# A change to a kernel

A Trainium2 kernel in raw Bass. Each change is traced through the code before it is run; then its result is given, and at the end why.

## The inputs

From the reference program:

~~~python
D_MODEL = 1024
BATCH = 1
SEQ = 256
DEPTH = 2
FOX_HEADS = 8
FOX_HEAD_DIM = 64
FOX_W = FOX_HEADS * FOX_HEAD_DIM
FORGET_BIAS_MEAN = 3.0
FORGET_W_SCALE = 0.1
RET_HEADS = 8
RET_QK_DIM = 64
RET_V_DIM = 128
RET_QK_W = RET_HEADS * RET_QK_DIM
RET_V_W = RET_HEADS * RET_V_DIM
RET_CHUNK = 128
MLA_HEADS = 8
MLA_Q_RANK = 384
MLA_KV_RANK = 256
MLA_NOPE_DIM = 64
MLA_ROPE_DIM = 32
MLA_V_DIM = 64
MLA_QK_DIM = MLA_NOPE_DIM + MLA_ROPE_DIM
MLA_V_W = MLA_HEADS * MLA_V_DIM
N_BRANCHES = 3
Q_BLOCK = 128
ROPE_THETA = 10000.0
RMS_EPS = 1e-6
D_FF = 3584
N_EXPERTS = 8
TOP_K = 2
N_DENSE = (DEPTH + 1) // 2
N_MOE = DEPTH // 2
IN_SPLITS = (FOX_W, FOX_W, FOX_W, FOX_HEADS,
             RET_QK_W, RET_QK_W, RET_V_W, RET_V_W,
             MLA_Q_RANK, MLA_KV_RANK, MLA_ROPE_DIM,
             N_BRANCHES * D_MODEL)
D_IN = 3 * FOX_W + FOX_HEADS + 2 * RET_QK_W + 2 * RET_V_W + MLA_Q_RANK + MLA_KV_RANK + MLA_ROPE_DIM + N_BRANCHES * D_MODEL
~~~

The reference program's inputs, by name, type and shape:

~~~text
x: float32 [1, 256, 1024]
norm_mix_w: float32 [2, 1024]
w_in: float32 [2, 1024, 8360]
fox_f_bias: float32 [2, 8]
ret_gn_w: float32 [2, 1024]
mla_q_norm_w: float32 [2, 384]
mla_kv_norm_w: float32 [2, 256]
mla_w_uq: float32 [2, 384, 768]
mla_w_uk: float32 [2, 256, 512]
mla_w_uv: float32 [2, 256, 512]
w_br_fox: float32 [2, 512, 1024]
w_br_ret: float32 [2, 1024, 1024]
w_br_mla: float32 [2, 512, 1024]
w_out: float32 [2, 1024, 1024]
norm_ffn_w: float32 [2, 1024]
dense_w_gate: float32 [1, 1024, 3584]
dense_w_up: float32 [1, 1024, 3584]
dense_w_down: float32 [1, 3584, 1024]
moe_w_router: float32 [1, 1024, 8]
moe_w_gate: float32 [1, 8, 1024, 3584]
moe_w_up: float32 [1, 8, 1024, 3584]
moe_w_down: float32 [1, 8, 3584, 1024]
final_norm_w: float32 [1024]
~~~

## The kernel

This version passes the check below. Parts that the changes do not touch are left out, as marked.

~~~python
from contextlib import ExitStack
import numpy as np
import concourse.bass as bass
from concourse import mybir
F32 = mybir.dt.float32
F32R = mybir.dt.float32r
BF16 = mybir.dt.bfloat16
I32 = mybir.dt.int32
ALU = mybir.AluOpType
ACT = mybir.ActivationFunctionType
AX = mybir.AxisListType
P = 128
D = 1024
SEQ = 256
DEPTH = 2
HEADS = 8
FOX_D = 64
RET_K, RET_V = 64, 128
# ... lines 19 to 23 left out
EPS = 1e-6
THETA = 10000.0
NB = SEQ // P
KC = D // P
MASKED = -1e30
CUM_PARTS = 3
CUM_ROWS = 32 * CUM_PARTS
WIDTHS = dict(fq=512, fk=512, fv=512, ff=8, rq=512, rk=512, rv=1024, rg=1024,
              cq=Q_RANK, ckv=KV_RANK, kr=ROPE, gl=3 * D)
START = {}
_at = 0
for _name, _w in WIDTHS.items():
    START[_name] = _at
    _at += _w
D_IN = _at
CONST_PARTS = dict(ident=P, causal=2 * P, cum=2 * P, decay=HEADS * 2 * P, ret_cos=NB * RET_K,
                   ret_sin=NB * RET_K, mla_cos=NB * ROPE, mla_sin=NB * ROPE, iota=P,
                   before=N_EXPERTS * N_EXPERTS)
CONST_AT = {}
_at = 0
for _name, _w in CONST_PARTS.items():
    CONST_AT[_name] = _at
    _at += _w
N_CONST = _at
FIRST_CONST = CONST_AT["decay"]
N_PARAM = DEPTH * KC + DEPTH * (Q_RANK + KV_RANK) // P
PARAM_AT = dict(gn=0, qn=DEPTH * KC, kvn=DEPTH * KC + DEPTH * Q_RANK // P)
def shape_constants():
    c = np.zeros((P, N_CONST), np.float32)
    def put(name, a):
        c[:, CONST_AT[name]:CONST_AT[name] + CONST_PARTS[name]] = a.reshape(P, -1)
    i = np.arange(P)
    put("ident", np.eye(P, dtype=np.float32))
    put("causal", np.concatenate([np.zeros((P, P)), np.where(i[None] <= i[:, None], 0.0, MASKED)], 1))
    put("cum", (i[:, None] <= np.arange(2 * P)[None]).astype(np.float32))
    gamma = 1.0 - 2.0 ** (-5.0 - np.arange(HEADS, dtype=np.float64))
    gap = np.arange(2 * P)[None] - i[:, None]
    decay = np.where(gap[:, None] >= 0, np.exp(np.maximum(gap, 0)[:, None] * np.log(gamma)[None, :, None]), 0.0)
    put("decay", decay * RET_K ** -0.5)
    for name, d in (("ret", RET_K), ("mla", ROPE)):
        inv = np.float32(THETA) ** (-np.arange(0, d, 2, dtype=np.float32) / np.float32(d))
        ang = (np.arange(SEQ, dtype=np.float32)[:, None] * inv.astype(np.float32)[None]).astype(np.float32)
        cos, sin = np.cos(ang), np.sin(ang)
        put(name + "_cos", np.concatenate([cos, cos], 1).reshape(NB, P, d).transpose(1, 0, 2))
        put(name + "_sin", np.concatenate([-sin, sin], 1).reshape(NB, P, d).transpose(1, 0, 2))
    put("iota", np.broadcast_to(i[None], (P, P)))
    e = np.arange(N_EXPERTS)
    put("before", np.broadcast_to((e[None, :] < e[:, None]).astype(np.float32), (P, N_EXPERTS, N_EXPERTS)))
    return c
GCOLS = 2048
MIX_RING = 4
DENSE_RING = 6
EXPERT_RING = 7
PAIR_RING = 3
AHEAD = 2
FT = 512
N_FT = D_FF // FT
DENSE_STEP = 6
N_DENSE_TURNS = D_FF // 256 // 2
EXPERT_G = 6 * N_FT
def mixer_plan():
    steps = []
    def project(tile, n, sides=()):
        sides = list(sides)
        for j in range(n):
            steps.append(("granule", tile, j, j == n - 1))
            if sides:
                for s in sides.pop(0):
                    steps.append(("side",) + s)
    def side(what, k=0):
        steps.append(("side", what, k))
    def turn(tile):
        steps.append(("turn", tile))
    side("norm_mix")
    project("fq", 2)
    project("ff", 1)
    project("cq", 2)
    project("ckvkr", 2)
    side("forget")
    project("fk", 2)
# ... lines 104 to 143 stand in the diff
    steps.append(("granule", "ret1", 1, True))
    steps.append(("granule", "out0", 0, False))
    turn("mergedT1")
    steps.append(("granule", "out1", 0, False))
    steps.append(("granule", "out0", 1, True))
    steps.append(("granule", "out1", 1, True))
    side("norm_ffn")
    return steps
PLAN = mixer_plan()
TAKEN_BY_ACT_ALONE = ("rg0", "rg1", "gate")
TAKEN_BY_DVE_ALONE = ("fox", "ret", "mla")
TAKEN_BY_THE_NORM = ("out",)
def takers(tile):
    if tile.startswith(TAKEN_BY_ACT_ALONE):
        return 1, 0
    if tile[:-1] in TAKEN_BY_THE_NORM:
        return 0, 0
    if tile[:-1] in TAKEN_BY_DVE_ALONE:
        return 0, 1
    return 1, 1
class Tiles:
    def __init__(self):
        self.bank, self.before, self.act, self.dve = {}, {}, {}, {}
        last, alternate, a, d = {}, 0, 0, 0
        for layer in range(DEPTH):
            for step in PLAN:
                if step[0] == "side":
                    continue
                key = layer, step[1]
                if step[0] == "turn" or step[2] == 0:
                    if step[1] in ("mergedT0", "mergedT1"):
                        self.bank[key], self.before[key] = 4 + 2 * int(step[1][-1]), None
                    else:
                        bank = 2 * (alternate % 2)
                        alternate += 1
                        self.bank[key], self.before[key] = bank, last.get(bank)
                        last[bank] = key
                if step[0] == "turn" or step[3]:
                    by_act, by_dve = takers(step[1])
                    a, d = a + by_act, d + by_dve
                    self.act[key], self.dve[key] = a, d
TILES = Tiles()
def numbered(keys_of):
    number = {}
    for layer in range(DEPTH):
        for step in PLAN:
            for key in keys_of(step):
                number[(layer,) + key] = len(number)
    return number
def scores_in(step):
    if step[0] == "side" and (step[1], step[2] < (16 if step[1] == "softmax" else HEADS)) in (
            ("softmax", True), ("retention", True)):
        yield step[1:]
def right_in(step):
    if step[1] == "cumulate":
        yield "cumulate", 0
    elif step[1] == "softmax" and 1 <= step[2] < 17 or step[1] == "retention" and step[2]:
        yield step[1], step[2] - 1
USE_OF_6 = numbered(scores_in)
USE_OF_7 = numbered(right_in)
TURNS = numbered(lambda step: [step[1:]] if step[0] == "turn" else [])
WIDE_SPLITS = numbered(lambda step: [step[1:]] if step[0] == "turn" and step[1][:-1] in (
    "oretT", "mergedT") else [])
def use_of_6(layer, what, k):
    return USE_OF_6[layer, what, k]
def use_of_7(layer, what, k):
    return USE_OF_7[layer, what, k]
def turn_count(layer, tile):
    return TURNS[layer, tile] + 1
def gate_slot(tile):
    branch, half = int(tile[4]), int(tile[5])
    return (branch + 3 * half) % 5
N_PARTS = 4
MISC_USES = N_PARTS + 1 + N_FT
MISC_ACT = 1 + N_FT
MISC_DVE = N_PARTS + N_FT
def misc_taken(u, E, half):
    a = max(u - N_PARTS + 1, 0)
    d = u + 1 if u < N_PARTS else u
    return E * MISC_ACT + (1 + a), E * MISC_DVE + (1 + max(d, 0) + N_PARTS * half)
# ... lines 224 to 231 left out
        self.slot, self.loads, self.before = [], [], []
# ... lines 233 to 240 left out
            else:
                s = (g - G_MOE) % EXPERT_RING
            loads[s] += 1
            self.slot.append(s)
            self.loads.append(loads[s])
            self.before.append(last[s])
            last[s] = g
STREAM = Stream()
def expert_order():
    order = []
    for i in range(N_FT + 1):
        if i < N_FT:
            order += [("gate", i, 0), ("gate", i, 1), ("up", i, 0), ("up", i, 1)]
        if i > 0:
            order += [("down", i - 1, 0), ("down", i - 1, 1)]
    return order
EXPERT_ORDER = expert_order()
def build(nc, x, norm_mix_w, w_in, fox_f_bias, ret_gn_w, mla_q_norm_w, mla_kv_norm_w, mla_w_uq,
          mla_w_uk, mla_w_uv, w_br_fox, w_br_ret, w_br_mla, w_out, norm_ffn_w, dense_w_gate,
          dense_w_up, dense_w_down, moe_w_router, moe_w_gate, moe_w_up, moe_w_down, final_norm_w,
          consts, out):
    ctx = ExitStack()
    def sb(name, shape, dtype=F32):
        return ctx.enter_context(nc.sbuf_tensor(name, shape, dtype))
    def sem(name):
        return ctx.enter_context(nc.semaphore(name))
    with ctx:
        x_sb = sb("x_sb", [P, NB, D])
        cst = sb("cst", [P, N_CONST])
        param_T = sb("param_T", [P, N_PARAM])
        hT_hi = sb("hT_hi", [P, KC, SEQ], F32R)
        hT_lo = sb("hT_lo", [P, KC, SEQ], F32R)
        raw_low = sb("raw_low", [P, MIX_RING, GCOLS])
        w_hi = sb("w_hi", [P, PAIR_RING, GCOLS], F32R)
        w_lo = sb("w_lo", [P, PAIR_RING, GCOLS], F32R)
        pick_head = sb("pick_head", [CUM_ROWS, HEADS], BF16)
        forget_bias = sb("forget_bias", [P, DEPTH, HEADS])
        router_raw = sb("router_raw", [P, KC, N_EXPERTS])
        router_w = sb("router_w", [P, KC, 2, N_EXPERTS], F32R)
        cum_01 = sb("cum_01", [P, 2 * P], F32R)
        stat = sb("stat", [P, 64])
        eps_col = sb("eps_col", [P, 1])
        zeros = sb("zeros", [P, P], F32R)
        table_loaded = sb("table_loaded", [P, 1])
        ARENA = 83 * 1024
        arena = sb("arena", [P, ARENA // 4])
        base = nc.sbuf_base - ARENA
        used = {}
        def at(region, offset, name, shape, dtype=F32):
            size = 4 * int(np.prod(shape[1:]))
            used[region] = max(used.get(region, 0), offset + size)
            start = dict(A=0, B=16384, C=28672, D=40960, R=57344, E=65536, X=0)[region]
            assert start + offset + size <= ARENA, (name, start + offset + size)
            return nc.alloc_sbuf_tensor_at(name, shape, dtype, offset=base + start + offset)
        K = 1024
        cq = at("A", 0, "cq", [P, NB, Q_RANK])
        ckvkr = at("A", 3 * K, "ckvkr", [P, NB, KV_RANK + ROPE])
        cqT_hi = at("A", 5632, "cqT_hi", [P, Q_RANK // P, SEQ], F32R)
        cqT_lo = at("A", 5632 + 3 * K, "cqT_lo", [P, Q_RANK // P, SEQ], F32R)
        ckvT_hi = at("A", 5632 + 6 * K, "ckvT_hi", [P, KV_RANK // P, SEQ], F32R)
        ckvT_lo = at("A", 5632 + 8 * K, "ckvT_lo", [P, KV_RANK // P, SEQ], F32R)
        omlaT_hi = at("A", 0, "omlaT_hi", [P, 4, SEQ], F32R)
        omlaT_lo = at("A", 4 * K, "omlaT_lo", [P, 4, SEQ], F32R)
        mergedT_hi = at("A", 0, "mergedT_hi", [P, KC, SEQ], F32R)
        mergedT_lo = at("A", 8 * K, "mergedT_lo", [P, KC, SEQ], F32R)
        mv = at("A", 12 * K, "mv", [P, NB, 512])
        o_ret = at("A", 8 * K, "o_ret", [P, NB, D])
        fqT = at("B", 0, "fqT", [P, 4, SEQ])
        fkT = at("B", 4 * K, "fkT", [P, 4, SEQ])
        fv = at("B", 8 * K, "fv", [P, NB, 512])
        rg = at("B", 0, "rg", [P, NB, D])
        mq = at("C", 0, "mq", [P, NB, HEADS, QK])
        mk = at("C", 6 * K, "mk", [P, NB, HEADS, QK])
        rv = at("C", 0, "rv", [P, NB, D])
        merged = [at("B", 8 * K, "merged0", [P, NB, 512]), at("C", 8 * K, "merged1", [P, NB, 512])]
        mqT = at("D", 0, "mqT", [P, HEADS, SEQ])
        mkT = at("D", 8 * K, "mkT", [P, HEADS, SEQ])
        gates = [at("D", 4 * K * i, f"gates{i}", [P, NB, 512]) for i in range(4)]
        normed = at("D", 0, "normed", [P, NB, D])
        norm_row = at("D", 8 * K, "norm_row", [P, D])
# ... lines 321 to 328 stand in the diff
        rq = at("R", 0, "rq", [P, NB, HEADS, RET_K])
        rk = at("R", 4 * K, "rk", [P, NB, HEADS, RET_K])
        mixed = at("R", 0, "mixed", [P, NB, 512])
        rqT = at("E", 0, "rqT", [P, 4, SEQ])
        rkT = at("E", 4 * K, "rkT", [P, 4, SEQ])
        ofoxT_hi = at("E", 8 * K, "ofoxT_hi", [P, 4, SEQ], F32R)
        ofoxT_lo = at("E", 12 * K, "ofoxT_lo", [P, 4, SEQ], F32R)
        prob = at("E", 16 * K, "prob", [P, 2, 384])
        forget = sb("forget", [P, 4, NB, HEADS])
        bn = sb("bn", [P, HEADS, NB, 6])
        ret_stat = sb("ret_stat", [P, NB, HEADS, 2])
        ret_dev = sb("ret_dev", [P, NB, HEADS])
        prob_T = sb("prob_T", [P, 2, 384])
        raw_high = at("X", ARENA - 4 * GCOLS * 2, "raw_high", [P, DENSE_RING - MIX_RING, GCOLS])
        d_silu = at("X", 0, "d_silu", [P, 2, 512])
        d_act = at("X", 4 * K, "d_act", [P, 2, 512])
        d_act_hi = at("X", 8 * K, "d_act_hi", [P, 2, 512], F32R)
        d_act_lo = at("X", 12 * K, "d_act_lo", [P, 2, 512], F32R)
        h_hi = at("X", 8 * K, "h_hi", [P, NB, D], F32R)
        h_lo = at("X", 16 * K, "h_lo", [P, NB, D], F32R)
        chosen_01 = at("X", 24 * K, "chosen_01", [P, NB, N_EXPERTS], F32R)
        logits_T = at("X", 25 * K, "logits_T", [2 * N_EXPERTS, SEQ])
        route = sb("route", [P, 2 * N_EXPERTS + 1, 4])
        onehot = at("X", 28 * K, "onehot", [P, NB, P], F32R)
        onehot_T = at("X", 29 * K, "onehot_T", [P, SEQ], F32R)
        xg_hi = at("X", 30 * K, "xg_hi", [P, KC, P], F32R)
        xg_lo = at("X", 34 * K, "xg_lo", [P, KC, P], F32R)
        e_silu = at("X", 38 * K, "e_silu", [P, 2, FT])
        e_act = at("X", 42 * K, "e_act", [P, 2, FT])
        e_actT_hi = at("X", 46 * K, "e_actT_hi", [P, 2, 4, P], F32R)
        e_actT_lo = at("X", 50 * K, "e_actT_lo", [P, 2, 4, P], F32R)
        y_hi = at("X", 54 * K, "y_hi", [P, D], F32R)
        y_lo = at("X", 58 * K, "y_lo", [P, D], F32R)
        assert 62 * K <= ARENA - 4 * GCOLS * 2
        rt = at("X", 54 * K, "rt", [P, 5, NB, N_EXPERTS])
        pairs = at("X", 55 * K, "pairs", [P, 2, NB, N_EXPERTS, N_EXPERTS])
        final_row = at("X", 0, "final_row", [P, D])
        result = at("X", 8 * K, "result", [P, NB, D])
        final_scratch = at("X", 16 * K, "final_scratch", [P, NB, D])
        ranks_next = sb("ranks_next", [P, NB])
        weights_here = sb("weights_here", [P, NB])
        most = sb("most", [P, 1], I32)
        ps = ctx.enter_context(nc.psum_tensor("ps", [P, 8, 512], F32))
        consts_in, tables_in, params_in, small_in, final_row_in, final_in = (sem(n) for n in (
            "consts_in", "tables_in", "params_in", "small_in", "final_row_in", "final_in"))
        norm_row_in = sem("norm_row_in")
        x_in = [sem(f"x_in{b}") for b in range(NB)]
        raw_in = [sem(f"raw_in{i}") for i in range(EXPERT_RING)]
        hi_split, lo_split = sem("hi_split"), sem("lo_split")
        granule_used = sem("granule_used")
        act_step, dve_step = sem("act_step"), sem("dve_step")
        params_turned, params_ready = sem("params_turned"), sem("params_ready")
        zeroed = sem("zeroed")
        router_hi_ready, router_lo_ready = sem("router_hi_ready"), sem("router_lo_ready")
        tile_act, tile_dve = sem("tile_act"), sem("tile_dve")
        turned_ready = sem("turned_ready")
        source_ready = sem("source_ready")
        first_bank_hi = sem("first_bank_hi")
        inverse_ready = sem("inverse_ready")
        x_block, normed_ready = sem("x_block"), sem("normed_ready")
        out_block0, d_block0 = sem("out_block0"), sem("d_block0")
        normed_turned, norm_hi, norm_lo = sem("normed_turned"), sem("norm_hi"), sem("norm_lo")
        deviation = sem("deviation")
        logits_abs, log_terms, forget_ready = sem("logits_abs"), sem("log_terms"), sem("forget_ready")
        scores_ready, scores_taken = sem("scores_ready"), sem("scores_taken")
        row_max_ready, prob_exp, prob_ready = sem("row_max_ready"), sem("prob_exp"), sem("prob_ready")
        right_ready, right_act, neg_cum_ready = sem("right_ready"), sem("right_act"), sem("neg_cum_ready")
        heads_ready, heads_act, heads_dve = sem("heads_ready"), sem("heads_act"), sem("heads_dve")
        final_sq = sem("final_sq")
        ranks_copied, weights_copied = sem("ranks_copied"), sem("weights_copied")
        ret_var_ready, ret_dev_ready = sem("ret_var_ready"), sem("ret_dev_ready")
        h_hi_ready, h_lo_ready = sem("h_hi_ready"), sem("h_lo_ready")
        d_opened, d_silu_ready, d_act_ready = sem("d_opened"), sem("d_silu_ready"), sem("d_act_ready")
        d_hi_ready, d_lo_ready = sem("d_hi_ready"), sem("d_lo_ready")
        logits_copied, logits_turned, counts_ready = sem("logits_copied"), sem("logits_turned"), sem("counts_ready")
        logits_ready, logit_max_ready, logit_exp = sem("logits_ready"), sem("logit_max_ready"), sem("logit_exp")
        chosen_ready, ranks_ready, route_ready = sem("chosen_ready"), sem("ranks_ready"), sem("route_ready")
        onehot_ready, gathered, xg_hi_ready, xg_lo_ready = (sem(n) for n in (
            "onehot_ready", "gathered", "xg_hi_ready", "xg_lo_ready"))
        e_silu_ready, e_act_ready = sem("e_silu_ready"), sem("e_act_ready")
# ... lines 409 to 431 left out
        def mixer_granule(layer, tile, j):
# ... lines 433 to 437 left out
            if tile in ("fv", "rq", "rk"):
# ... lines 439 to 445 left out
            if tile.startswith("gate"):
                return pick(w, 4 * j, 4, START["gl"] + D * int(tile[4]) + 512 * int(tile[5]), 512)
# ... lines 448 to 453 left out
            w = dict(fox=w_br_fox, ret=w_br_ret, mla=w_br_mla, out=w_out)[tile[:-1]][layer]
# ... lines 455 to 462 left out
        def dense_granule(p, turn):
# ... lines 464 to 468 left out
            return 2, D, dense_w_down[0, bass.ds(r0, 256), :].rearrange("(k p) c -> p k c", p=P)
        def expert_granule(p, e):
            what, i, half = EXPERT_ORDER[p]
            if what == "down":
                rows = slice(FT * i + 256 * half, FT * i + 256 * (half + 1))
                return 2, D, moe_w_down[0, e, rows, :].rearrange("(k p) c -> p k c", p=P)
# ... lines 475 to 485 left out
        def operand(tile):
# ... lines 487 to 493 left out
            if tile[:-1] == "ret":
# ... lines 495 to 500 left out
        def token_dst(tile, b):
# ... lines 502 to 507 left out
            if tile in ("rq", "rk"):
                return (rq if tile == "rq" else rk)[:, b].rearrange("p h d -> p (h d)"), 512
            buffer = dict(cq=cq, ckvkr=ckvkr, fv=fv, uv=mv)[tile]
            return buffer[:, b], buffer.shape[2]
        def turn_sources(tile):
# ... lines 513 to 515 left out
            else:
# ... lines 517 to 520 left out
                else:
                    src, first, n = dict(cqT=(cq, 0, 3), ckvT=(ckvkr, 0, 2), rqT=(rq, 0, 4), rkT=(rk, 0, 4))[tile]
                by_token = (lambda b: src[:, b].rearrange("p h d -> p (h d)")) if src in (rq, rk) else (lambda b: src[:, b])
# ... lines 524 to 635 left out
        def _(pe):
# ... lines 637 to 702 left out
            def turn(layer, tile):
                banks_free(layer, tile)
                if tile[:-1] == "mergedT":
                    tile_done(layer, "ret" + tile[-1])
# ... lines 707 to 712 left out
            def scores(layer, k):
# ... lines 714 to 723 left out
                for b in range(NB):
# ... lines 725 to 727 left out
                    if fox:
# ... lines 729 to 731 left out
                        mm(dst, cum_parts[:, queries], pick_h.broadcast_to([CUM_ROWS, keys]), start=False, stop=False)
                        i = mm(dst, pick_h.broadcast_to([CUM_ROWS, P]), neg_parts[:, 0:keys], start=False, stop=True)
# ... lines 734 to 765 left out
            def retention_scores(layer, r):
                pe.wait_ge(scores_taken, use_of_6(layer, "retention", r))
# ... lines 768 to 774 left out
            def retention_values(layer, r):
                pe.wait_ge(scores_taken, use_of_6(layer, "retention", r) + 1)
                pe.wait_ge(right_act, use_of_7(layer, "retention", r))
                if r == 0:
                    tile_done(layer, "rv1")
# ... lines 780 to 795 left out
            def side(layer, what, k):
# ... lines 797 to 813 left out
                elif what == "retention":
# ... lines 815 to 836 left out
            def dense_turn(turn_no, last):
                g0 = turn_no * DENSE_STEP
                for p in range(DENSE_STEP):
# ... lines 840 to 852 left out
                    else:
                        pe.wait_ge(d_hi_ready, turn_no * 2 + i2 + 1)
                        pe.wait_ge(d_lo_ready, turn_no * 2 + i2 + 1)
                        wh, wl = w_parts(g, D)
# ... lines 857 to 919 left out
            def expert(E, half):
# ... lines 921 to 927 left out
                for p, (what, i, part) in enumerate(EXPERT_ORDER):
# ... lines 929 to 940 left out
                    if what == "down":
                        wh, wl = w_parts(g, D)
# ... lines 943 to 982 left out
        def _(act):
# ... lines 984 to 1010 left out
            def take(layer, tile, g):
# ... lines 1012 to 1021 left out
                elif tile in ("rg0", "rg1"):
# ... lines 1023 to 1051 left out
            def norm(layer, what):
                n = norm_number(layer, what)
                table_of(ACT.Sqrt)
                for b in range(NB):
# ... lines 1056 to 1062 left out
                    af(stat[:, 16 + b:17 + b], stat[:, b:b + 1], ACT.Sqrt, bias=eps_col[:], scale=1.0 / D).then_inc(deviation, 1)
# ... lines 1064 to 1078 left out
            def side(layer, what, k):
# ... lines 1080 to 1092 left out
                elif what == "cumulate":
# ... lines 1094 to 1099 left out
                    af(cum_parts[:], ps[0:CUM_ROWS, 7, 0:SEQ], ACT.Copy).then_inc(right_act, 1)
# ... lines 1101 to 1115 left out
                elif what == "retention" and k:
                    act.wait_ge(right_ready, use_of_7(layer, "retention", k - 1) + 1)
                    af(o_ret[:, :, RET_V * (k - 1):RET_V * k], ps[:, 7, 0:SEQ].rearrange("p (b e) -> p b e", b=NB),
                       ACT.Copy).then_inc(right_act, 1)
                elif what == "ret_norm":
# ... lines 1121 to 1214 left out
            af(stat[:, 16:16 + NB], stat[:, 0:NB], ACT.Sqrt, bias=eps_col[:], scale=1.0 / D).then_inc(deviation, 1)
# ... lines 1216 to 1218 left out
        def _(dve):
# ... lines 1220 to 1238 left out
            def take(layer, tile, g):
# ... lines 1240 to 1250 left out
                elif tile[:-1] in ("fox", "ret", "mla"):
                    branch, half = ("fox", "ret", "mla").index(tile[:-1]), int(tile[-1])
# ... lines 1253 to 1337 left out
            def side(layer, what, k):
# ... lines 1339 to 1362 left out
                elif what == "cumulate":
# ... lines 1364 to 1371 left out
                    for i in range(1, CUM_PARTS):
                        rows = slice(32 * i, 32 * (i + 1))
                        then(v.tensor_tensor(cum_rest[rows], ps[rows, 7, 0:SEQ], cum_parts[rows], ALU.subtract))
                        then(v.tensor_copy(cum_parts[rows], cum_rest[rows]))
                    then(v.tensor_tensor(cum_parts[rows], cum_rest[rows], cum_parts[rows], ALU.subtract))
                    v.tensor_scalar(neg_parts[:], cum_parts[:], -1.0, None, ALU.mult).then_inc(neg_cum_ready, 1)
# ... lines 1378 to 1386 left out
                elif what in ("ret_rope_q", "ret_rope_k"):
                    t = rq if what[-1] == "q" else rk
# ... lines 1389 to 1420 left out
                elif what == "retention":
                    if k < HEADS:
                        use = use_of_6(layer, "retention", k)
# ... lines 1424 to 1427 left out
                    if k:
                        r = k - 1
                        dve.wait_ge(right_act, use_of_7(layer, "retention", r) + 1)
# ... lines 1431 to 1436 left out
                elif what == "ret_norm":
# ... lines 1438 to 1445 left out
                    tile_act_done(layer, "rg1")
# ... lines 1447 to 1605 left out
def kernel(**inputs):
# ... lines 1607 to 1619 left out
    out = nc.dram_tensor("out_0_dram", (1, SEQ, D), _mybir.dt.float32, kind="ExternalOutput").ap()
# ... lines 1621 to 1623 left out
~~~

## The check

Each version is built for the chip and then run in the instruction-level simulator with its race detector on. The run must end, and the outputs must be finite and agree with the reference within bounds. A version can fail by a data race, a semaphore race, a deadlock, NaN or inf, wrong values, a read of memory that it has not written, or a refusal by the build. The simulator fills memory that was never written with NaN and refuses most reads of bytes that still belong to an earlier tile. The race detector takes semaphore waits and drains, with what follows from them, as order. Queue order serves between TensorE's matmuls and transposes, except in the row-tile case below; on another engine it does not order a compute instruction's write after an earlier compute instruction's read, whatever the distance. It also counts as data races, when nothing orders them, two engines on one PSUM bank and 32-partition quadrant, reads included; two matmuls from different row tiles of one tiling mode into one bank and quadrant; and two Pool instructions in which different Q7 cores both read or both write the same 16 partitions, the cores being counted from each operand's start partition. A wait on an engine's compute instruction covers its earlier compute instructions. Most reads of SBUF or PSUM bytes last written under another tensor's name are refused, padding included.

## Change 1, to the kernel above

~~~diff
--- before.py
+++ after.py
@@ -104,40 +104,40 @@
     side("latent_norm")
     project("fv", 2)
     side("cumulate")
+    project("rq", 2)
     turn("cqT")
     turn("ckvT")
     sm = lambda k: ("softmax", k)
+    ret = lambda k: ("retention", k)
     project("uq0", 1, [[sm(0)]])
     project("uq1", 1, [[sm(1)]])
     side("mla_rope_q")
     project("uk", 1, [[sm(2)]])
     side("mla_make_k")
     project("uv", 1, [[sm(3)]])
-    project("rq", 2, [[sm(4)], [sm(5)]])
     side("ret_rope_q")
-    project("rk", 2, [[sm(6)], [sm(7)]])
+    project("rk", 2, [[sm(4)], [sm(5)]])
     for t in ("mqT0", "mqT1", "mkT0", "mkT1"):
         turn(t)
     side("ret_rope_k")
-    project("rv0", 2, [[sm(8)], [sm(9)]])
-    project("rv1", 2, [[sm(10)], [sm(11)]])
+    project("rv0", 2, [[sm(6)], [sm(7)]])
+    project("rv1", 2, [[sm(8)], [sm(9)]])
     turn("rqT")
-    project("rg0", 2, [[sm(12)], [sm(13)]])
+    project("rg0", 2, [[sm(10)], [sm(11)]])
     turn("rkT")
-    project("rg1", 2, [[sm(14)], [sm(15)]])
-    ret = lambda k: ("retention", k)
-    project("gate00", 2, [[sm(16), ret(0)], [sm(17), ret(1)]])
-    project("gate10", 2, [[ret(2)], [ret(3)]])
-    project("gate20", 2, [[ret(4)], [ret(5)]])
-    project("fox0", 1, [[ret(6)]])
-    project("mla0", 1, [[ret(7)]])
-    project("gate01", 2, [[ret(8)], [("ret_norm", 0)]])
-    project("gate11", 2)
-    project("gate21", 2)
+    project("rg1", 2, [[sm(12)], [sm(13)]])
+    project("gate00", 2, [[sm(14)], [sm(15)]])
+    project("gate10", 2, [[sm(16)], [sm(17), ret(0)]])
+    project("gate20", 2, [[ret(1)], [ret(2)]])
+    project("fox0", 1, [[ret(3)]])
+    project("mla0", 1, [[ret(4)]])
+    project("gate01", 2, [[ret(5)], [ret(6)]])
+    project("gate11", 2, [[ret(7)], [ret(8)]])
+    project("gate21", 2, [[("ret_norm", 0)]])
+    project("fox1", 1)
     turn("oretT0")
-    project("fox1", 1)
+    project("mla1", 1)
     turn("oretT1")
-    project("mla1", 1)
     project("ret0", 2)
     steps.append(("granule", "ret1", 0, False))
     turn("mergedT0")
@@ -321,8 +321,8 @@
         gates.append(at("R", 4 * K, "gates4", [P, NB, 512]))
         turned = at("E", 0, "turned", [P, NB, HEADS, RET_K])
         log_f = at("D", 4 * K, "log_f", [P, NB, P])
-        cum_parts = at("D", 5 * K, "cum_parts", [CUM_ROWS, SEQ], BF16)
-        neg_parts = at("D", 6 * K, "neg_parts", [CUM_ROWS, SEQ], BF16)
+        cum_parts = sb("cum_parts", [CUM_ROWS, SEQ], BF16)
+        neg_parts = sb("neg_parts", [CUM_ROWS, SEQ], BF16)
         cum_rest = at("D", 7 * K, "cum_rest", [CUM_ROWS, SEQ])
         latent_scratch = at("C", 0, "latent_scratch", [P, 2 * NB, Q_RANK])
         params = at("C", 0, "params", [N_PARAM, P])
~~~

### Trace

1. The diff, in order.
 - Plan, `rq`: its two granules move ahead of `turn("cqT")`. It touches R+0..4K, a bank pair and the tile counts.
 - Softmax steps: sm(4) to sm(17) move to later tiles (`rk` carries 4,5; `rv0` 6,7; `rv1` 8,9; `rg0` 10,11; `rg1` 12,13; `gate00` 14,15; `gate10` 16,17).
 - Retention and tail: ret(0) follows sm(17) and ret(8) falls in `gate11`. `ret_norm` falls in `gate21`, `fox1` precedes `turn("oretT0")`, and `mla1` precedes `turn("oretT1")`.
 - Storage: `cum_parts` and `neg_parts` leave D+5K and D+6K for their own `sb` tensors.

2. Storage space. Each new tensor is 256 bf16 = 512 bytes a partition, so 1024 more.
 - x_sb 8192, cst 3264·4 = 13056, param_T 104, hT pair 16384, raw_low 32768, w pair 49152: 119656.
 - pick_head 16, forget_bias 64, router_raw 256, router_w 512, cum_01 1024, stat 256, eps_col 4, zeros 512, table_loaded 4: 122304.
 - arena 84992: 207296.
 - forget 256, bn 384, ret_stat 128, ret_dev 64, prob_T 3072, route 272, three small ones 20: 211492.
 - With the change: 212516. The Trainium skill's SBUF page gives about 208 KiB usable, which is 212992. Rounding each small tensor up to 32 bytes adds 188, giving 212704. It fits, narrowly. `base` is computed just after the arena, so later `sb` calls do not move the arena names.

3. Is the new `cum_parts` written before it is read? `af(cum_parts[:], ps[0:CUM_ROWS, 7, 0:SEQ], ACT.Copy)` fills all 96 rows. The loop then rewrites rows 32..63 and 64..95, and `neg_parts[:]` is written whole before `neg_cum_ready`. The operands keep start partitions 0, 32 and 64 and bf16. All bytes are written under their own names.

4. Why the move matters: mqT is D+0..8K, which contained D+5K and D+6K. In the new plan the mqT turns follow sm(5), while sm(6) and sm(7) are still forget-attention heads reading `cum_parts`. At the old address these would have been overwritten; at the new one they survive. `log_f` (D+4K) and `cum_rest` (D+7K) serve the forget and cumulate sides, both ahead of the turns. No conflict remains in D here.

5. Does a gate land on mqT or mkT while an MLA head still needs it?
 - `project` appends the granule before its side, so gate00's second granule closes the tile and ACT takes it before sm(15).
 - gate_slot("gate00") = 0, so the write covers D+0..4K. A head of mqT takes 256·4 = 1 KiB, so that is heads 0..3, scored by sm(8)..sm(11) if heads follow k in order.
 - sm(14) and sm(15) want heads 6 and 7, at D+6K..8K. These are untouched, as is mkT at D+8K..16K.
 - gate10 is slot 1, D+4K..8K. It closes after sm(16), whose score range `step[2] < 16` is already over. The last head's scores precede it in PE program order, and ACT's take follows PE work on that tile. The skill's TensorE page says matmuls complete in program order, so a wait on the gate's matmul covers earlier score reads.
 - gate20 (slot 2, D+8K) and gate01 (slot 3, D+12K) come later still.
 The overlap is confined to heads already scored.

6. Region B: `rg` covers fqT and fkT (B+0..8K). The last fox scores are sm(7), after rv0's second granule. rg0 is taken after sm(10). `fv` at B+8K is last read by head 7's value product at sm(9), while merged0 is first written by fox0 after ret(2). Both are clear.

7. Region C: `rv` overlays mq and mk. The four mqT and mkT turns stand before rv0, as PE steps. merged1 at C+8K..12K does not meet rv at C+0..8K. Clear.

8. Region A: mv is A+12K..16K and o_ret is A+8K..16K. The write `o_ret[:, :, RET_V * (k - 1):RET_V * k]` starts at ret(1). The last mv read is head 15's value product at sm(17). The order is sm(16), sm(17), ret(0), ret(1), and ACT waits `right_ready` of a later matmul. Ordered.

9. Regions R and E. rq is written earlier, at R+0..4K. The other R names are rk at +4K, mixed and gates4; the earlier layer's mixed and gates4 were consumed before its merge. Layer 0's dense scratch reaches 16K and raw_high starts at 67K, outside R at 56K..64K. rqT and rkT (E+0..8K) are turned after ret_rope_k, so `turned` is no longer wanted. Mixed overwrites rq at mla0, after turn rqT. Clear.

10. Counters. `Tiles`, `numbered(scores_in)`, `numbered(right_in)` and `TURNS` walk PLAN, so bank predecessors and counts follow the new order.
 - Bank 6 uses: softmax 0..15 get 0..15, ret(0)..ret(7) get 16..23 in layer 0.
 - Bank 7: cumulate 0, softmax rights 1..16 (sm(1)..sm(16)), retention rights 17..24.
 - The relative order of latent_norm, mla_rope_q, mla_make_k, ret_rope_q, ret_rope_k and ret_norm is unchanged, so a sequential source count keeps its meaning. `WIDE_SPLITS` still meets oretT0, oretT1, mergedT0, mergedT1.

11. Could a wait point forward?
 - ret(0) needs the rq and rk turns, and ret(1) needs rv1: all earlier.
 - ret_norm waits for rg1 and retention 7: rg1 is earlier, ret(8) lies in gate11.
 - fox0 needs gate00 and the fox heads, complete by sm(17). mla0 needs gate20, which is earlier. fox1 needs gate01, mla1 needs gate21, ret1 needs gate11: all earlier.
 - gate21 reuses slot 0 after fox0, which consumed gate00. DVE has fox0 earlier in its plan; the ACT wait itself is in left-out lines.
 No cycle appears.

12. The tail. oretT's destination is in left-out lines. oretT0 still follows gate21, the last projection of hT before the turn, and now also follows fox1, so any operand shared with ofoxT or hT is less exposed than before. oretT1 follows mla1. ret0 follows both turns. out0 and out1, open together, take consecutive alternations and so stay on distinct bank pairs.

13. Weighing. No fault shows in the printed lines. The riskiest new access is sm(14) and sm(15) reading mqT after gate00 has taken D+0..4K, closed by `gates = [at("D", 4 * K * i, ...)` against 1 KiB per head. The remaining risk is hard-coded plan order in left-out lines, and the thin SBUF margin. The forecast is a pass.

Verdict before the run: it passes the check (chance of passing: 77 in 100).

### Result

The version passed the check.

## Why change 1 passed

A near version read memory that it had not written, or went out of bounds:

~~~text
RuntimeError: Attempt to read data for sbuf tensor cum_parts_81 (id: 56) accessed memory that's potentially conflicting with
  - mqT_70 (line 294, 
~~~

From that version to this one:

~~~diff
--- before.py
+++ after.py
@@ -322,6 +322,6 @@
         turned = at("E", 0, "turned", [P, NB, HEADS, RET_K])
         log_f = at("D", 4 * K, "log_f", [P, NB, P])
-        cum_parts = at("D", 5 * K, "cum_parts", [CUM_ROWS, SEQ], BF16)
-        neg_parts = at("D", 6 * K, "neg_parts", [CUM_ROWS, SEQ], BF16)
+        cum_parts = sb("cum_parts", [CUM_ROWS, SEQ], BF16)
+        neg_parts = sb("neg_parts", [CUM_ROWS, SEQ], BF16)
         cum_rest = at("D", 7 * K, "cum_rest", [CUM_ROWS, SEQ])
         latent_scratch = at("C", 0, "latent_scratch", [P, 2 * NB, Q_RANK])
~~~

The riskiest consequence of the new plan is the life of `cum_parts` and `neg_parts`. The score matmuls read both, as in `mm(dst, cum_parts[:, queries], ...)`, under `if fox:`. In the old plan `project("rk", 2, [[sm(6)], [sm(7)]])` ended the eight forget-attention heads before the `mqT0`, `mqT1`, `mkT0`, `mkT1` turns. The new plan carries only `sm(5)` by then; `sm(6)` and `sm(7)` follow in `rv0`.

`mqT` is 8 heads × 256 × 4 = 8192 bytes at D+0, so it covers the old addresses D+5K and D+6K. `cum_parts = sb("cum_parts", [CUM_ROWS, SEQ], BF16)` and its `neg_parts` twin take both tensors out of the arena, so the turns cannot write over them.

The near version differs in those two lines only. Its run was refused on a read of `cum_parts_81` whose bytes conflicted with `mqT_70`. That is the late forget-attention read after the turn, most likely at `sm(6)`; the message does not name the step. The address rule comes from the code, and the refusal of bytes last written under another name is the check's. No run shows a fault from the 1024 added bytes a partition: the build took them.

On a chip. No chip run of this version is shown, and a pass in the simulator leaves that open.

The trace in hindsight. The forecast was right. Step 4 decided it: it found the heads still to come and the overlap at D+5K and D+6K.

Step 13 is false: "sm(14) and sm(15) reading mqT after gate00 has taken D+0..4K". `project("gate00", 2, [[sm(14)], [sm(15)]])` puts `sm(14)` before the closing granule, so only `sm(15)` comes after it, as step 5 itself says. Step 13 also ranks this above the access of step 4, which the near version shows failing.

The space sum of step 2 recounts to 212516 bytes against about 208 KiB, and the build settles that doubt. Steps 5, 8, 9, 11 and 12 lean on left-out bodies: head numbering, the ACT and DVE takes, the destination of `oretT`. The pass covers them in the simulator only.

To carry over. When a plan reorder moves readers past a step that writes an overlaid arena, list each name sharing those bytes and check that its last read still precedes the overwrite, or that it has storage of its own.
